# A change to a kernel

A Trainium2 kernel in raw Bass. Each change is traced through the code before it is run; then its result is given, and at the end why.

## The inputs

From the reference program:

~~~python
D_MODEL = 1024
BATCH = 1
SEQ = 256
DEPTH = 2
GRID_W = 64
CTX_LEN = 256
HEAD_DIM = 64
BRANCH_WIDTH = D_MODEL // 2
N_BRANCH = 4
DIFF_HEADS = BRANCH_WIDTH // (2 * HEAD_DIM)
NA_HEADS = BRANCH_WIDTH // HEAD_DIM
NA_KH = 8
NA_KW = 16
GQA_Q_HEADS = BRANCH_WIDTH // HEAD_DIM
GQA_KV_HEADS = 2
SWA_Q_HEADS = BRANCH_WIDTH // HEAD_DIM
SWA_KV_HEADS = 2
SWA_WINDOW = 128
Q_BLOCK = 128
D_FF = ((8 * D_MODEL // 3 + 255) // 256) * 256
FFN_RES_WEIGHT = 0.5
ROPE_THETA = 10000.0
NORM_EPS = 1e-6
N_MOD = 9
kernel_name = "hybrid_gated_branch_dit_block"
_drawn_inputs = setup_inputs
def setup_inputs(seed: int = 0) -> dict:
    key = jax.random.key(seed)
    ks = jax.random.split(key, 20)
    _, in_width = _segments()
    f32 = jnp.float32
    def w(k, shape, fan_in, mult=1.0):
        return jax.random.normal(k, shape, f32) * (mult * fan_in ** -0.5)
    def gain(k, shape):
        return 1.0 + 0.05 * jax.random.normal(k, shape, f32)
    return {
        "x": jax.random.normal(ks[0], (BATCH, SEQ, D_MODEL), f32),
        "c": jax.random.normal(ks[1], (BATCH, D_MODEL), f32),
        "ctx": jax.random.normal(ks[2], (BATCH, CTX_LEN, D_MODEL), f32),
        "c_ctx": jax.random.normal(ks[3], (D_MODEL,), f32),
        "w_mod": w(ks[4], (DEPTH, D_MODEL, N_MOD * D_MODEL), D_MODEL, 0.5),
        "b_mod": 0.02 * jax.random.normal(ks[5], (DEPTH, N_MOD * D_MODEL), f32),
        "norm_gain": gain(ks[6], (DEPTH, 6, D_MODEL)),
        "ffn_w_gate": w(ks[7], (DEPTH, 2, D_MODEL, D_FF), D_MODEL),
        "ffn_w_up": w(ks[8], (DEPTH, 2, D_MODEL, D_FF), D_MODEL),
        "ffn_w_down": w(ks[9], (DEPTH, 2, D_FF, D_MODEL), D_FF),
        "w_in": w(ks[10], (DEPTH, D_MODEL, in_width), D_MODEL),
        "w_branch": w(ks[11], (DEPTH, N_BRANCH, BRANCH_WIDTH, D_MODEL), BRANCH_WIDTH),
        "w_out": w(ks[12], (DEPTH, D_MODEL, D_MODEL), D_MODEL),
        "diff_lambda": 0.1 * jax.random.normal(ks[13], (DEPTH, 4, HEAD_DIM), f32),
        "diff_subln": gain(ks[14], (DEPTH, 2 * HEAD_DIM)),
        "na_bias": 0.1 * jax.random.normal(ks[15], (DEPTH, NA_HEADS, 2 * NA_KH - 1, 2 * NA_KW - 1), f32),
        "qk_norm": gain(ks[16], (DEPTH, 2, HEAD_DIM)),
        "sink": 0.5 * jax.random.normal(ks[17], (DEPTH, SWA_Q_HEADS), f32),
    }
def setup_inputs(seed=0):
    import zlib
    import numpy as np
    out = dict(_drawn_inputs(seed))
    spreads = {}
    factors = {'diff_lambda': 4.549,
     'diff_subln': 2.866,
     'na_bias': 32.311,
     'qk_norm': 8.0,
     'sink': 63.607}
    for name, (base, spread) in spreads.items():
        noise = np.random.default_rng([zlib.crc32(name.encode()), seed]).standard_normal(out[name].shape)
        drawn = base * np.exp(spread * noise) if base else spread * noise
        out[name] = jnp.asarray(drawn.astype(out[name].dtype))
    for name, factor in factors.items():
        out[name] = (out[name] * factor).astype(out[name].dtype)
    return out
~~~

## The kernel

This version passes the check below. Parts that the changes do not touch are left out, as marked.

~~~python
import math
from contextlib import ExitStack
import numpy as np
import concourse.bass as bass
from concourse import mybir
F32 = mybir.dt.float32
F32R = mybir.dt.float32r
ALU = mybir.AluOpType
ACT = mybir.ActivationFunctionType
AX = mybir.AxisListType
P = 128
D = 1024
DEPTH = 2
S_X = 256
S_C = 256
S_ALL = S_X + S_C
GRID_W = 64
HD = 64
KT = D // P
BW = D // 2
BT = BW // P
FF = ((8 * D // 3 + 255) // 256) * 256
FT = FF // P
# ... lines 24 to 32 left out
SLOTS = 4
EXTRA = 2
AHEAD = 2
HEAD = 6
JOINS = (0, 0, 1, 2, 3, 4)
H_PARTS = 4
DOWN_K = (6, 5, 6, 5)
# ... lines 40 to 63 left out
    at, after = MOD_FIRST * KT, {}
# ... lines 65 to 83 left out
    at, starts = 0, {}
# ... lines 85 to 110 left out
        self.sem, self.base = sem, base
    def at(self, k):
        return self.base + k
# ... lines 114 to 116 left out
    def new(self, name, total):
        if name not in self.sems:
            self.sems[name] = self.ctx.enter_context(self.nc.semaphore(name))
            self.counts[name] = 0
        s = Signal(self.sems[name], self.counts[name])
        self.counts[name] += total
        return s
def past(k):
    return not isinstance(k, int) or k > 0
# ... lines 126 to 128 left out
def build(nc, tokens, small, cond, weights, mods_first, mods, na_rows, h_kept, c_kept, out, stop=None):
    STARTS, N_UNITS = unit_starts()
    SLOT_OF, USE_OF, FREE_AT = unit_places()
    WIDTHS = [DOWN_K[u % 4] if name.startswith("down") else 8 for layer in range(DEPTH) for name, count in layer_units(layer) for u in range(count)]
    with ExitStack() as ctx:
# ... lines 134 to 138 left out
        KB = 1024
        at = 0
# ... lines 141 to 143 left out
        w_high = [place(f"w_high{i}", [8, P], F32R, at + 4 * KB * i) for i in range(SLOTS)]; at += 16 * KB
        u_high = place("u_high", [KT, S_ALL], F32R, at)
        u_low = place("u_low", [KT, S_ALL], F32R, at + 16 * KB)
# ... lines 147 to 153 left out
        post = place("post", [3 * DEPTH, KT, 2], F32, at); at += 3 * DEPTH * KT * 8
        c_pad = place("c_pad", [KT, MOD_PAD], F32, at); at += KT * MOD_PAD * 4
        sq = place("sq", [2, S_ALL], F32, at); at += 4 * KB
# ... lines 157 to 168 left out
        hid_high = place("hid_high", [FT, S_ALL], F32R, big)
        hid_low = place("hid_low", [FT, S_ALL], F32R, big + 44 * KB)
# ... lines 171 to 192 left out
        silu_g = place("silu_g", [2, S_ALL], F32, acc_at)
        hid = place("hid", [2, S_ALL], F32, acc_at + 4 * KB)
        sq_y = place("sq_y", [2, S_ALL], F32, acc_at)
        hy = place("hy", [2, S_ALL], F32, acc_at + 4 * KB)
# ... lines 197 to 199 left out
        ps = ctx.enter_context(nc.psum_tensor("ps", [P, 8, 512], F32))
# ... lines 201 to 212 left out
        signals = Signals(nc, ctx)
# ... lines 214 to 226 left out
        high_made = signals.new("weights_high_made", 0)
        low_made = signals.new("weights_low_made", 0)
        used = signals.new("weights_used", 0)
# ... lines 230 to 234 left out
        def fetch(sp, n):
            s, width = SLOT_OF[n], WIDTHS[n]
            if FREE_AT[n] > 0:
                sp.wait_ge(used.sem, FREE_AT[n])
# ... lines 239 to 244 left out
        def split_high(act, n):
            s, width = SLOT_OF[n], WIDTHS[n]
            act.wait_ge(landed[s].sem, USE_OF[n] * 16)
            act.activation(w_high[s][:, 0:width], raw[s][:, 0:width], ACT.Copy).then_inc(high_made.sem, 1)
        def split_low(dve, n):
            s, width = SLOT_OF[n], WIDTHS[n]
            dve.wait_ge(high_made.sem, n + 1)
            dve.tensor_tensor(w_low[s][:, 0:width], raw[s][:, 0:width],
                              w_high[s][:, 0:width], ALU.subtract).then_inc(low_made.sem, 1)
        def product_high(pe, n, n0, outs, x_high, x_low, first=True, before=None):
            s = SLOT_OF[n]
            pe.wait_ge(high_made.sem, n + 1)
            for o, terms in outs:
                for a, (w, x) in enumerate(terms):
                    if before:
                        before(x)
                    pe.matmul(o, w_high[s][:, w], x_high(x), start=first and a == 0, stop=False)
                    pe.matmul(o, w_high[s][:, w], x_low(x), start=False, stop=False)
        def product_low(pe, n, n0, outs, x_high, last=True):
            s = SLOT_OF[n]
            pe.wait_ge(low_made.sem, n + 1)
            for o, terms in outs:
# ... lines 267 to 272 stand in the diff
        def split_next(act_or_dve, f, n, n0):
            if n + AHEAD < N_UNITS:
                f(act_or_dve, n + AHEAD)
        c_silu = signals.new("c_silu", 1)
# ... lines 277 to 292 left out
        def mod_copy(act, k):
# ... lines 294 to 296 left out
            act.activation(mod_row[:, :], ps[:, mod_bank(k), 0:P], ACT.Copy).then_inc(mod_copied.sem, 1)
        def mod_turn(pe, k):
            pe.wait_ge(mod_copied.sem, k + 1)
            pe.matmul(ps[:, mod_bank(k), S_X:S_X + 4], mod_row[:, :], sm("pick"), start=True, stop=True).then_inc(mod_turned.sem, 1)
# ... lines 301 to 306 left out
        def mod_tile(dve, q):
# ... lines 308 to 314 left out
            for s in range(2):
                done = dve.tensor_tensor_reduce(out=ps[:, 4 + 2 * s:6 + 2 * s].rearrange("p a b -> p (a b)"), in0=mod_raw[i % MOD_SLOTS][:, :], in1=c_all[:, s],
                                                scale=1.0, scalar=b_mod[:, tile, s:s + 1], op0=ALU.mult, op1=ALU.add,
# ... lines 318 to 333 left out
        def segments(T):
            return [(0, 0, S_X)] + ([(1, S_X, S_ALL)] if T > S_X else [])
# ... lines 336 to 338 left out
        def root(act, of, into, steps, scale):
            act.activation(into, of, ACT.Ln, scale=scale, bias=eps[:, 0:1]).then_inc(steps.sem, 1)
            act.wait_ge(steps.sem, steps.at(1))
            act.activation(into, into, ACT.Exp, scale=-0.5).then_inc(steps.sem, 1)
# ... lines 343 to 348 stand in the diff
                self.summed = signals.new("norm_summed", 3)
                self.y_root = signals.new("y_rstd", 2)
                self.power_steps = signals.new("power_steps", 4)
                self.h_root = signals.new("h_rstd", 2)
# ... lines 353 to 357 left out
                self.ready = signals.new("u_ready", KT)
            def tensor(self, pe):
# ... lines 360 to 364 left out
                pe.wait_ge(r.squared.sem, r.squared.at(KT))
                pe.matmul(ps[:, 7, 0:T], ones[:, :], sq[:, 1, 0:T], start=False, stop=True).then_inc(self.summed.sem, 1)
# ... lines 367 to 380 left out
            def scalar(self, act):
# ... lines 382 to 389 left out
                for k in range(KT):
                    act.wait_ge(self.scaled.sem, self.scaled.at(k + 1))
                    if past(k - 1):
                        act.wait_ge(self.ready.sem, self.ready.at(k - 1))
# ... lines 394 to 398 left out
                    act.activation(u_high[:, k, 0:T], sq[:, k % 2, 0:T], ACT.Copy).then_inc(self.high.sem, 1)
                    if k < 2:
                        split_high(act, self.n0 + HEAD - 2 + k)
            def vector(self, dve):
                T = self.T
                mods_known(dve, (self.shift + KT) // KT)
                for s in range(2):
                    d = dve.scalar_tensor_tensor(out=pre[:, 3 * self.l + self.j, :, s], in0=mod[:, self.shift + KT:self.shift + 2 * KT, s], scalar=1.0,
                                                 in1=gain_of[self.l][:, 2 * self.j], op0=ALU.add, op1=ALU.mult)
                d.then_inc(self.derived.sem, 1)
                r, R, steps = rstd[:, 0, 0:T], rstd[:, 1, 0:T], self.power_steps
                def scale_y(k):
                    dve.tensor_tensor(y[:, k, 0:T], y[:, k, 0:T], r, ALU.mult).then_inc(self.y_scaled.sem, 1)
                def add_y(k):
                    dve.wait_ge(self.y_scaled.sem, self.y_scaled.at(k + 1))
# ... lines 414 to 420 stand in the diff
                scale_y(0)
                dve.wait_ge(self.summed.sem, self.summed.at(3))
                dve.wait_ge(steps.sem, steps.at(1))
                dve.scalar_tensor_tensor(out=ssq[:, 0:T], in0=ps[:, 3, 0:T], scalar=2.0, in1=ssq[:, 0:T],
                                         op0=ALU.mult, op1=ALU.add).then_inc(steps.sem, 1)
                dve.wait_ge(steps.sem, steps.at(2))
                dve.tensor_tensor(ssq[:, 0:T], ssq[:, 0:T], r, ALU.mult).then_inc(steps.sem, 1)
                dve.wait_ge(steps.sem, steps.at(3))
                dve.tensor_tensor(power[:, 0:T], power[:, 0:T], ssq[:, 0:T], ALU.add).then_inc(steps.sem, 1)
# ... lines 430 to 433 left out
                for k in range(KT):
                    dve.wait_ge(self.h_ready.sem, self.h_ready.at(k + 1))
                    if past(k - 1):
                        dve.wait_ge(self.whole.sem, self.whole.at(k - 1))
                    dve.tensor_tensor(tmp[:, k % 2, 0:T], h[:, k, 0:T], R, ALU.mult).then_inc(self.scaled.sem, 1)
                    if 1 <= k < KT - 1:
                        scale_y(k + 1)
                    if k:
                        low(k - 1)
                    if k < KT - 1:
                        add_y(k + 1)
                low(KT - 1)
                for n in range(self.n0 + AHEAD, self.n0 + HEAD):
                    split_low(dve, n)
# ... lines 448 to 453 stand in the diff
                        pe.wait_ge(made.sem, made.at(k + 1))
                        for e in range(HEAD - 2):
                            turn(e, k, x)
                    if k == 0:
                        pe.wait_ge(high_made.sem, self.n0 + HEAD - 1)
                    if k == 1:
                        pe.wait_ge(high_made.sem, self.n0 + HEAD)
                    for x in (u_high, u_low):
                        turn(HEAD - 2, k, x)
                    if k:
                        for x in (u_high, u_low):
# ... lines 465 to 475 stand in the diff
                self.copied = signals.new("power_copied", 1)
                self.h_root = signals.new("h_rstd", 2)
                self.derived = signals.new("pre_derived", KT)
# ... lines 479 to 481 left out
                self.ready = signals.new("u_ready", KT)
# ... lines 483 to 491 left out
            def head(self, pe, banks, W):
                def turn(e, k, x):
                    pe.matmul(ps[:, banks[e], 0:W], w_high[SLOT_OF[self.n0 + e]][:, k], x[:, k, 0:W], start=k == 0 and x is u_high, stop=False)
                for k in range(KT):
                    if k < KT - 1:
                        mod_first_product(pe, k + 1)
                    for made, x in ((self.high, u_high), (self.ready, u_low)):
                        pe.wait_ge(made.sem, made.at(k + 1))
                        for e in range(2):
                            if k == 0:
                                pe.wait_ge(high_made.sem, self.n0 + e + 1)
# ... lines 503 to 505 left out
                    for e in range(2, HEAD):
                        if JOINS[e] == k:
                            pe.wait_ge(high_made.sem, self.n0 + e + 1)
# ... lines 509 to 511 left out
            def scalar(self, act):
                act.wait_ge(c_loaded.sem, 16)
                act.wait_ge(ones_set.sem, ones_set.at(3))
                act.activation(c_pad[:, :, 0:2], smv("c", pattern="p (k s) -> p k s", s=2), ACT.Silu).then_inc(c_silu.sem, 1)
                load_ln_exp(act)
                for k in range(KT):
# ... lines 518 to 521 left out
                    act.activation(sq[:, k % 2], h[:, k], ACT.Square).then_inc(self.squared.sem, 1)
# ... lines 523 to 525 left out
                for k in range(KT):
                    act.wait_ge(self.scaled.sem, self.scaled.at(k + 1))
                    act.wait_ge(self.derived.sem, self.derived.at(k + 1))
                    if past(k - 1):
                        act.wait_ge(self.ready.sem, self.ready.at(k - 1))
# ... lines 531 to 535 left out
                    act.activation(u_high[:, k], sq[:, k % 2], ACT.Copy).then_inc(self.high.sem, 1)
# ... lines 537 to 545 left out
                for s in range(2):
                    act.activation(c_all[:, s], c_all[:, s], ACT.Silu).then_inc(c_made.sem, 1)
            def vector(self, dve):
                for k in range(KT):
                    dve.wait_ge(self.squared.sem, self.squared.at(k + 1))
                    if k == 0:
                        dve.tensor_copy(ssq[:, :], sq[:, 0]).then_inc(self.added.sem, 1)
                    else:
                        dve.wait_ge(self.added.sem, self.added.at(k))
                        dve.tensor_tensor(ssq[:, :], ssq[:, :], sq[:, k % 2], ALU.add).then_inc(self.added.sem, 1)
                dve.wait_ge(self.summed.sem, self.summed.at(1))
                dve.wait_ge(self.h_root.sem, self.h_root.at(1))
                dve.tensor_copy(power[:, :], ps[:, 7]).then_inc(self.copied.sem, 1)
                dve.wait_ge(early_loaded.sem, 16)
                dve.wait_ge(self.h_root.sem, self.h_root.at(2))
                def scale(k):
                    if past(k - 1):
                        dve.wait_ge(self.whole.sem, self.whole.at(k - 1))
                    dve.tensor_tensor(tmp[:, k % 2], h[:, k], rstd[:, 1], ALU.mult).then_inc(self.scaled.sem, 1)
                def derive(k):
                    mod_add(dve, k)
                    dve.wait_ge(mod_added.sem, k + 1)
                    dve.tensor_scalar(pre[:, 0, k], mod[:, KT + k], 1.0, gain_of[0][:, 0, k:k + 1], ALU.add, ALU.mult).then_inc(self.derived.sem, 1)
# ... lines 569 to 571 left out
                for k in range(KT):
                    dve.wait_ge(self.high.sem, self.high.at(k + 1))
                    dve.tensor_tensor(u_low[:, k], sq[:, k % 2], u_high[:, k], ALU.subtract).then_inc(self.ready.sem, 1)
# ... lines 575 to 578 left out
                    if 1 <= k <= HEAD:
# ... lines 580 to 582 left out
                for l in range(DEPTH):
# ... lines 584 to 586 left out
                    dve.tensor_tensor(prod, dl[:, :, 0], dl[:, :, 1], ALU.mult).then_inc(st.sem, 1)
                    dve.wait_ge(st.sem, st.at(5 * l + 1))
                    dve.tensor_reduce(lam[:, l, 0:2], prod, AX.X, ALU.add).then_inc(st.sem, 1)
                    dve.tensor_scalar(lam[:, l, 6:7], smv("subln", l, DEPTH), 1.0 - lam_init, None, ALU.mult).then_inc(st.sem, 1)
                    dve.wait_ge(self.lam_exp.sem, self.lam_exp.at(l + 1))
                    dve.tensor_tensor(lam[:, l, 4:5], lam[:, l, 3:4], lam[:, l, 2:3], ALU.subtract).then_inc(st.sem, 1)
                    dve.wait_ge(st.sem, st.at(5 * l + 4))
                    dve.tensor_scalar(lam[:, l, 5:6], lam[:, l, 4:5], -lam_init, None, ALU.add).then_inc(st.sem, 1)
        class Hidden(Stage):
# ... lines 596 to 601 stand in the diff
            def bank(self, i, f, g):
                return 6 + g if i == 1 and f == 0 else 2 * f + g
            def tensor(self, pe):
                def two_tiles(i):
                    for e, unit in enumerate(self.units):
                        n0 = self.n0 + e
                        n = n0 + len(self.units) * i
                        f, g = unit
                        if g == 0 and past(2 * i + f - 1) and n >= self.n0 + HEAD:
# ... lines 611 to 616 stand in the diff
                self.norm.head(pe, [self.bank(e // len(self.units), *self.units[e % len(self.units)]) for e in range(HEAD)], self.T)
                repeat(FT // 2, two_tiles)
            def scalar(self, act):
                def two_tiles(i):
                    for e, unit in enumerate(self.units):
                        n0 = self.n0 + e
                        n = n0 + len(self.units) * i
                        if n - self.n0 + AHEAD >= HEAD:
# ... lines 625 to 628 left out
                repeat(FT // 2, two_tiles)
            def finish(self, act, i, e):
                unit, n = self.units[e], self.n0 + e + len(self.units) * i
                if unit[1] == 0:
# ... lines 633 to 638 stand in the diff
                def two_tiles(i):
                    for e, unit in enumerate(self.units):
                        n0 = self.n0 + e
                        n = n0 + len(self.units) * i
                        if n - self.n0 + AHEAD >= HEAD:
# ... lines 644 to 662 stand in the diff
        class Result(Stage):
            def result_signals(self, layer, j):
                self.l, self.j = layer, j
                self.final = (layer, j) == (DEPTH - 1, 2)
                crossed = 0 if self.final else KT
                self.derived = signals.new("post_derived", 1)
                self.squared = signals.new("y_squared", KT)
                self.squares = signals.new("y_squares_added", KT - 1)
                self.copied = signals.new("y_copied", KT)
                self.gain_squared = signals.new("scaled_y_squared", crossed)
                self.energies = signals.new("scaled_y_squares_added", crossed)
# ... lines 674 to 679 stand in the diff
                for s in range(2):
                    d = dve.scalar_tensor_tensor(out=post[:, 3 * self.l + self.j, :, s], in0=mod[:, g:g + KT, s],
                                                 scalar=1.0 if self.j == 1 else 0.5, in1=gain_of[self.l][:, 2 * self.j + 1],
                                                 op0=ALU.mult, op1=ALU.mult)
                d.then_inc(self.derived.sem, 1)
                if self.j == 1:
                    dve.wait_ge(h_back.sem, 16 * (self.l + 1))
            def take(self, act, m, b):
                T = self.T
                if m == 0:
# ... lines 690 to 698 stand in the diff
                if past(m - 1):
                    act.wait_ge(self.energies.sem, self.energies.at(m - 1))
                for s, c, d in segments(T):
                    i = act.activation(sq_y[:, b, c:d], ps[:, b, c:d], ACT.Square, scale=post[:, 3 * self.l + self.j, m, s:s + 1])
                i.then_inc(self.gain_squared.sem, 1)
            def add(self, dve, m, b):
                T = self.T
                if m < KT - 1:
                    dve.wait_ge(self.squared.sem, self.squared.at(m + 1))
                    if m == 0:
                        dve.tensor_copy(ssq[:, 0:T], sq[:, b, 0:T]).then_inc(self.squares.sem, 1)
                    else:
                        dve.wait_ge(self.squares.sem, self.squares.at(m))
                        dve.tensor_tensor(ssq[:, 0:T], ssq[:, 0:T], sq[:, b, 0:T], ALU.add).then_inc(self.squares.sem, 1)
                if self.final:
                    return
                dve.wait_ge(self.copied.sem, self.copied.at(m + 1))
                dve.tensor_tensor(hy[:, b, 0:T] if m else cross[:, 0:T], y[:, m, 0:T], h[:, m, 0:T], ALU.mult).then_inc(self.crossed.sem, 1)
# ... lines 717 to 721 left out
                dve.tensor_tensor(energy[:, 0:T], energy[:, 0:T], sq_y[:, b, 0:T], ALU.add).then_inc(self.energies.sem, 1)
                dve.wait_ge(self.crossed.sem, self.crossed.at(m + 1))
                if past(m - 1):
                    dve.wait_ge(self.crosses.sem, self.crosses.at(m - 1))
                dve.tensor_tensor(cross[:, 0:T], cross[:, 0:T], hy[:, b, 0:T], ALU.add).then_inc(self.crosses.sem, 1)
        class Down(Result):
            def __init__(self, layer, j, T, hidden):
# ... lines 729 to 735 stand in the diff
            def tensor(self, pe):
                def two_rows(i, last):
                    for e, unit in enumerate(self.units):
                        n0 = self.n0 + e
                        n = n0 + len(self.units) * i
                        r, part = unit
                        if part == 0 and past(2 * i + r - 1):
                            pe.wait_ge(self.freed.sem, self.freed.at(2 * i + r - 1))
# ... lines 744 to 749 stand in the diff
                self.rows(two_rows)
            def scalar(self, act):
                def two_rows(i, last):
                    for e, unit in enumerate(self.units):
                        n0 = self.n0 + e
                        n = n0 + len(self.units) * i
# ... lines 756 to 758 left out
                    self.finish(act, i, e)
                load_ln_exp(act)
                self.rows(two_rows)
# ... lines 762 to 769 stand in the diff
                        n0 = self.n0 + e
# ... lines 771 to 778 stand in the diff
        class Residual(Stage):
            def __init__(self, layer, j, T, result):
                self.l, self.j, self.T, self.result = layer, j, T, result
                self.summed = signals.new("y_summed", 1)
# ... lines 783 to 785 left out
            def tensor(self, pe):
# ... lines 787 to 789 left out
                pe.wait_ge(r.squared.sem, r.squared.at(KT))
                pe.matmul(ps[:, 7, 0:T], ones[:, :], sq[:, 1, 0:T], start=False, stop=True).then_inc(self.summed.sem, 1)
# ... lines 792 to 794 left out
            def vector(self, dve):
                T = self.T
                dve.wait_ge(self.y_root.sem, self.y_root.at(2))
                dve.wait_ge(self.result.copied.sem, self.result.copied.at(KT))
                def scale_y(k):
                    dve.tensor_tensor(y[:, k, 0:T], y[:, k, 0:T], rstd[:, 0, 0:T], ALU.mult).then_inc(self.y_scaled.sem, 1)
                scale_y(0)
                for k in range(KT):
# ... lines 803 to 805 left out
                    dve.tensor_tensor(h[:, k, 0:T], h[:, k, 0:T], y[:, k, 0:T], ALU.add).then_inc(self.h_ready.sem, 1)
        class Branch(Stage):
            def __init__(self, layer, index, T, norm, before):
                self.l, self.index, self.b, self.T, self.norm, self.before = layer, index, BRANCHES[index], T, norm, before
                b = self.b
                self.nk = N_K[b]
                self.tiles = BT + 2 * self.nk
# ... lines 813 to 819 stand in the diff
                self.steps = []
                for t in range(BT):
                    self.steps += [(t, q, 0, S_ALL) for q in (0, P)]
                    if T > S_X:
                        self.steps += [(t, q, S_X, S_C) for q in (S_X, S_X + P)]
                J = self.J = len(self.steps)
# ... lines 826 to 832 left out
                self.ahead = AHEAD_OF[T > S_X][index]
# ... lines 834 to 893 left out
            def carriers(self):
                keys, queries = list(range(self.nk)), list(range(self.nk, len(self.prep)))
                out, rotated = [], keys + queries if self.roped else []
                if self.before:
                    for c in range(BT):
                        turn = [i for i in rotated if min(i, BT - 1) == c] if self.b == "D" else []
                        out.append(("mix", c, turn, [] if self.normed else [i for i in keys if i + BT - self.nk == c]))
                    if not self.normed:
                        keys = []
                    if self.b == "D":
                        rotated = []
# ... lines 905 to 911 stand in the diff
            def values(self, v, tt):
                return v[:, tt, 0:self.nk * P], ps[:, tt, 0:self.nk * P]
            def score_bank(self, j):
                return 6 * (j % 2) if self.deep else 0
# ... lines 916 to 922 left out
            def out_of(self, p):
                return ps[:, 4 if self.deep else 4 + p % 2, 0:S_X]
# ... lines 925 to 932 left out
            def first_projections(self, pe):
                n1 = STARTS[self.l, "Aproj"]
                self.norm.head(pe, [self.projection_bank(u) for u in range(HEAD)], self.projection_width(0))
                for u in range(self.tiles):
                    W, bank = self.projection_width(u), self.projection_bank(u)
# ... lines 938 to 944 left out
            def window_part(self, pe, w, part):
# ... lines 946 to 951 left out
                banks = 1 if self.deep and w > self.ahead else 2
                if self.before and not self.before.mix_swapped and self.ahead - 1 <= w <= self.ahead:
                    pe.wait_ge(self.before.merged.sem, self.before.merged.at(KT))
                elif w >= banks:
                    pe.wait_ge(self.taken.sem, self.taken.at(w - banks + 1))
# ... lines 957 to 981 left out
            def tensor(self, pe):
# ... lines 983 to 995 left out
                for kind, c, _, _ in self.carriers():
# ... lines 997 to 1001 left out
                    for i in self.head_items(c):
# ... lines 1003 to 1007 left out
                        W = self.prep[i][1]
                        pe.matmul(ps[:, i % 4, 0:W], pairs, sq[:, i % 2, 0:W], start=True, stop=True).then_inc(self.head_summed.sem, 1)
# ... lines 1010 to 1048 left out
                def sub_sum(p):
# ... lines 1050 to 1052 left out
                    pe.matmul(ps[:, 4 + p % 2, S_X:2 * S_X], ones[:, :], sq[:, p % 2, 0:S_X], start=True, stop=True).then_inc(self.sub_summed.sem, 1)
# ... lines 1054 to 1081 left out
            def window_taken(self, act, w):
                kind, t, W = self.window[w]
                n = self.n_window + w
                act.wait_ge(used.sem, n + 1)
# ... lines 1086 to 1090 left out
            def heads_rstd(self, act):
                n = len(self.prep)
                load_ln_exp(act)
                for i in range(n):
                    act.wait_ge(self.head_summed.sem, self.head_summed.at(i + 1))
                    W = self.prep[i][1]
                    act.activation(self.rstd_of(i)[:, 0:W], ps[:, i % 4, 0:W], ACT.Ln, scale=1.0 / HD, bias=eps[:, 0:1]).then_inc(self.head_rstd.sem, 1)
                for i in range(n):
                    act.wait_ge(self.head_rstd.sem, self.head_rstd.at(i + 1))
                    r = self.rstd_of(i)[:, 0:self.prep[i][1]]
                    act.activation(r, r, ACT.Exp, scale=-0.5).then_inc(self.head_rstd.sem, 1)
            def rstd_of(self, i):
                return head_rstd[:, i] if i < 4 else rstd[:, 0]
            def head_square(self, act, i):
# ... lines 1105 to 1107 left out
                act.activation(sq[:, i % 2, 0:W], proj[:, slot, 0:W], ACT.Square).then_inc(self.head_squared.sem, 1)
            def keep_qk(self, act, i):
                slot, W, into = self.prep[i]
                if self.roped:
                    act.wait_ge(self.turned.sem, self.turned.at(i + 1))
                act.activation(into[:, 0:W], proj[:, slot, 0:W], ACT.Copy).then_inc(self.part_made.sem, 1)
            def scalar(self, act):
                b, T, J, NP = self.b, self.T, self.J, self.NP
                if not self.before:
                    n1 = STARTS[self.l, "Aproj"]
                    act.wait_ge(h_saved.sem, h_saved.at(16 * KT * (self.l + 1)))
                    for u in range(self.tiles):
                        if u + AHEAD >= HEAD:
                            split_next(act, split_high, n1 + u, n1 + u)
                        W, bank = self.projection_width(u), self.projection_bank(u)
                        act.wait_ge(used.sem, n1 + u + 1)
                        act.activation(proj[:, self.slots[u], 0:W], ps[:, bank, 0:W], ACT.Copy).then_inc(self.projected.sem, 1)
# ... lines 1125 to 1127 left out
                for tt in range(4):
                    act.wait_ge(self.v_turned.sem, self.v_turned.at(tt + 1))
                    into, of = self.values(v_all, tt)
                    act.activation(into, of, ACT.Copy).then_inc(self.v_made.sem, 1)
# ... lines 1132 to 1166 left out
                def high_of_out(p):
                    t, q, _, _ = self.steps[2 * p]
                    bank = 4 + p % 2
# ... lines 1170 to 1392 left out
            def na_after(self, w):
                if w == 0:
                    return list(range(NA_SLOTS))
                first = [j for j, step in enumerate(self.steps) if step[2] == 0]
# ... lines 1397 to 1457 left out
        for layer in range(DEPTH):
            last = layer == DEPTH - 1
            for j in range(3):
                T = S_ALL if j < 2 or not last else S_X
                norm = norms[layer, j] = Norm(layer, j, T, result) if result else Start()
# ... lines 1463 to 1475 left out
                else:
                    hidden = Hidden(layer, j, T, norm)
# ... lines 1478 to 1486 left out
        def _(sp):
            sp.dma_start(smalls[:, 0:SMALL_C], small[:, 0:SMALL_C]).then_inc(c_loaded.sem, 16)
            for i in range(H_PARTS):
                part = slice(i * KT // H_PARTS, (i + 1) * KT // H_PARTS)
# ... lines 1491 to 1501 left out
            for layer in range(DEPTH):
                for name, count in layer_units(layer):
                    for u in range(count):
# ... lines 1505 to 1529 left out
                        if layer == 0 and name[:2] in ("up", "do"):
                            if name[:2] == "up" and u == HEAD:
                                norm = norms[layer, int(name[2])]
# ... lines 1533 to 1566 left out
    seg, at = {}, 0
# ... lines 1568 to 1575 left out
def lay_out(inp):
# ... lines 1577 to 1585 left out
        for unit in units:
# ... lines 1587 to 1591 left out
    for l in range(DEPTH):
        def ffn(j):
# ... lines 1594 to 1596 left out
            units = []
            for m in range(KT):
                k0 = 0
# ... lines 1600 to 1635 left out
    part, half, fr = row // 32, row % 32 // 16, row % 16
# ... lines 1637 to 1672 left out
~~~

## The check

Each version is built for the chip and then run in the instruction-level simulator with its race detector on. The run must end, and the outputs must be finite and agree with the reference within bounds. A version can fail by a data race, a semaphore race, a deadlock, NaN or inf, wrong values, a read of memory that it has not written, or a refusal by the build. The simulator fills memory that was never written with NaN and refuses most reads of bytes that still belong to an earlier tile. The race detector takes semaphore waits and drains, with what follows from them, as order. Queue order serves between TensorE's matmuls and transposes, except in the row-tile case below; on another engine it does not order a compute instruction's write after an earlier compute instruction's read, whatever the distance. It also counts as data races, when nothing orders them, two engines on one PSUM bank and 32-partition quadrant, reads included; two matmuls from different row tiles of one tiling mode into one bank and quadrant; and two Pool instructions in which different Q7 cores both read or both write the same 16 partitions, the cores being counted from each operand's start partition. A wait on an engine's compute instruction covers its earlier compute instructions. Most reads of SBUF or PSUM bytes last written under another tensor's name are refused, padding included.

## Change 1, to the kernel above

~~~diff
--- before.py
+++ after.py
@@ -267,6 +267,14 @@
                 for a, (w, x) in enumerate(terms):
                     done = pe.matmul(o, w_low[s][:, w], x_high(x), start=False, stop=last and a == len(terms) - 1)
             done.then_inc(used.sem, 1)
+        def product_beside(pe, n, bank, terms, x, first=True, last=True):
+            s = SLOT_OF[n]
+            pe.wait_ge(high_made.sem, n + 1)
+            for a, (w, k) in enumerate(terms):
+                pe.matmul(ps[:, bank], w_high[s][:, w], x[:, k], start=first and a == 0, stop=False)
+            product_low(pe, n, n, [(ps[:, bank, 0:S_X], terms)], lambda k: x[:, k, 0:S_X], last)
+        def fold(dve, bank, into):
+            return dve.tensor_reduce(into, ps[:, bank].rearrange("p (s t) -> p t s", s=2), AX.X, ALU.add)
         def product(pe, n, n0, outs, x_high, x_low, first=True, last=True, before=None):
             product_high(pe, n, n0, outs, x_high, x_low, first, before)
             product_low(pe, n, n0, outs, x_high, last)
@@ -343,6 +351,7 @@
         class Norm(Stage):
             def __init__(self, layer, j, T, result):
                 self.l, self.j, self.T, self.result = layer, j, T, result
+                self.beside = T == S_X
                 self.n0 = STARTS[layer, "Aproj" if j == 1 else f"up{j}"]
                 self.shift = layer * MODT + 3 * j * KT
                 self.derived = signals.new("pre_derived", 1)
@@ -414,7 +423,8 @@
                     dve.tensor_tensor(h[:, k, 0:T], h[:, k, 0:T], y[:, k, 0:T], ALU.add).then_inc(self.h_ready.sem, 1)
                 def low(k):
                     dve.wait_ge(self.high.sem, self.high.at(k + 1))
-                    dve.tensor_tensor(u_low[:, k, 0:T], sq[:, k % 2, 0:T], u_high[:, k, 0:T], ALU.subtract).then_inc(self.ready.sem, 1)
+                    into = u_high[:, k, T:2 * T] if self.beside else u_low[:, k, 0:T]
+                    dve.tensor_tensor(into, sq[:, k % 2, 0:T], u_high[:, k, 0:T], ALU.subtract).then_inc(self.ready.sem, 1)
                 dve.wait_ge(self.y_root.sem, self.y_root.at(2))
                 dve.wait_ge(self.summed.sem, self.summed.at(2))
                 dve.tensor_tensor(ssq[:, 0:T], ps[:, 2, 0:T], r, ALU.mult).then_inc(steps.sem, 1)
@@ -448,6 +458,9 @@
             def head(self, pe, banks, W):
                 def turn(e, k, x):
                     pe.matmul(ps[:, banks[e], 0:W], w_high[SLOT_OF[self.n0 + e]][:, k], x[:, k, 0:W], start=k == 0 and x is u_high, stop=False)
+                if self.beside:
+                    self.head_beside(pe, banks)
+                    return
                 pe.wait_ge(high_made.sem, self.n0 + HEAD - 2)
                 for k in range(KT):
                     for made, x in ((self.high, u_high), (self.ready, u_low)):
@@ -465,11 +478,26 @@
                             turn(HEAD - 1, k - 1, x)
                 for x in (u_high, u_low):
                     turn(HEAD - 1, KT - 1, x)
+            def head_beside(self, pe, banks):
+                def turn(e, k):
+                    pe.matmul(ps[:, banks[e]], w_high[SLOT_OF[self.n0 + e]][:, k], u_high[:, k], start=k == 0, stop=False)
+                pe.wait_ge(high_made.sem, self.n0 + HEAD - 2)
+                for k in range(KT):
+                    pe.wait_ge(self.ready.sem, self.ready.at(k + 1))
+                    for e in range(HEAD - 2):
+                        turn(e, k)
+                    if k < 2:
+                        pe.wait_ge(high_made.sem, self.n0 + HEAD - 1 + k)
+                    turn(HEAD - 2, k)
+                    if k:
+                        turn(HEAD - 1, k - 1)
+                turn(HEAD - 1, KT - 1)
             def head_low(self, pe, e, bank, W):
                 product_low(pe, self.n0 + e, self.n0 + e, [(ps[:, bank, 0:W], [(k, k) for k in range(KT)])], lambda k: u_high[:, k, 0:W])
         class Start(Norm):
             def __init__(self):
                 self.l, self.j, self.T, self.result, self.n0, self.shift = 0, 0, S_ALL, None, STARTS[0, "up0"], 0
+                self.beside = False
                 self.squared = signals.new("h_squared", KT)
                 self.added = signals.new("h_squares_added", KT)
                 self.summed = signals.new("norm_summed", 1)
@@ -596,6 +624,9 @@
             def __init__(self, layer, j, T, norm):
                 self.n0, self.T, self.norm = STARTS[layer, f"up{j}"], T, norm
                 self.units, self.mods = UP_ALONE, f"up{j}" if layer == 0 else None
+                self.beside = norm.beside
+                self.gate_folded = signals.new("gate_folded", FT if self.beside else 0)
+                self.value_folded = signals.new("value_folded", FT if self.beside else 0)
                 self.silu = signals.new("silu_ready", FT)
                 self.steps = signals.new("hidden_steps", 2 * FT)
                 self.ready = signals.new("hidden_ready", FT)
@@ -611,6 +642,8 @@
                             pe.wait_ge(self.ready.sem, self.ready.at(2 * i + f - 1))
                         if n < self.n0 + HEAD:
                             self.norm.head_low(pe, n - self.n0, self.bank(i, f, g), self.T)
+                        elif self.beside:
+                            product_beside(pe, n, self.bank(i, f, g), [(k, k) for k in range(KT)], u_high)
                         else:
                             product(pe, n, n0, [(ps[:, self.bank(i, f, g), 0:self.T], [(k, k) for k in range(KT)])],
                                     lambda k: u_high[:, k, 0:self.T], lambda k: u_low[:, k, 0:self.T])
@@ -633,6 +666,10 @@
                     f = unit[0]
                     if past(2 * i + f - 1):
                         act.wait_ge(self.ready.sem, self.ready.at(2 * i + f - 1))
+                    if self.beside:
+                        act.wait_ge(self.gate_folded.sem, self.gate_folded.at(2 * i + f + 1))
+                        act.activation(silu_g[:, f, 0:self.T], silu_g[:, f, 0:self.T], ACT.Silu).then_inc(self.silu.sem, 1)
+                        return
                     act.wait_ge(used.sem, n + 1)
                     act.activation(silu_g[:, f, 0:self.T], ps[:, self.bank(i, f, 0), 0:self.T], ACT.Silu).then_inc(self.silu.sem, 1)
             def vector(self, dve):
@@ -644,19 +681,35 @@
                             split_next(dve, split_low, n, n0)
                         if e and self.units[e - 1][1] == 1:
                             self.gated(dve, i, self.units[e - 1][0], n - 1)
+                        if e and self.units[e - 1][1] == 0 and self.beside:
+                            self.fold_gate(dve, i, self.units[e - 1][0], n - 1)
                         mods_beside_unit(dve, self.mods, n - self.n0)
                     self.gated(dve, i, 1, n)
                 repeat(FT // 2, two_tiles)
+            def fold_gate(self, dve, i, f, n):
+                t = 2 * i + f
+                dve.wait_ge(used.sem, n + 1)
+                if past(t - 1):
+                    dve.wait_ge(self.steps.sem, self.steps.at(2 * (t - 2) + 1))
+                fold(dve, self.bank(i, f, 0), silu_g[:, f, 0:S_X]).then_inc(self.gate_folded.sem, 1)
             def gated(self, dve, i, f, n):
                 T, t = self.T, 2 * i + f
+                value = ps[:, self.bank(i, f, 1), 0:T]
                 dve.wait_ge(used.sem, n + 1)
+                if self.beside:
+                    if past(t - 1):
+                        dve.wait_ge(self.ready.sem, self.ready.at(t - 1))
+                    value = hid[:, f, 0:T]
+                    fold(dve, self.bank(i, f, 1), value).then_inc(self.value_folded.sem, 1)
+                    dve.wait_ge(self.value_folded.sem, self.value_folded.at(t + 1))
                 dve.wait_ge(self.silu.sem, self.silu.at(t + 1))
                 if past(t - 1):
                     dve.wait_ge(self.ready.sem, self.ready.at(t - 1))
-                dve.tensor_tensor(hid[:, f, 0:T], silu_g[:, f, 0:T], ps[:, self.bank(i, f, 1), 0:T], ALU.mult).then_inc(self.steps.sem, 1)
+                dve.tensor_tensor(hid[:, f, 0:T], silu_g[:, f, 0:T], value, ALU.mult).then_inc(self.steps.sem, 1)
                 dve.wait_ge(self.steps.sem, self.steps.at(2 * t + 1))
                 dst_h = hid_high[:, bass.ds(t, 1), 0:T].rearrange("p a t -> p (a t)")
-                dst_l = hid_low[:, bass.ds(t, 1), 0:T].rearrange("p a t -> p (a t)")
+                low = hid_high[:, bass.ds(t, 1), T:2 * T] if self.beside else hid_low[:, bass.ds(t, 1), 0:T]
+                dst_l = low.rearrange("p a t -> p (a t)")
                 dve.tensor_copy(dst_h, hid[:, f, 0:T]).then_inc(self.steps.sem, 1)
                 dve.wait_ge(self.steps.sem, self.steps.at(2 * t + 2))
                 dve.tensor_tensor(dst_l, hid[:, f, 0:T], dst_h, ALU.subtract).then_inc(self.ready.sem, 1)
@@ -674,6 +727,7 @@
                 self.crossed = signals.new("h_times_y", crossed)
                 self.crosses = signals.new("h_times_y_added", crossed and KT - 1)
                 self.freed = self.copied if self.final else self.gain_squared
+                self.source = ps
             def gains(self, dve):
                 g = self.l * MODT + (3 * self.j + 2) * KT
                 mods_known(dve, g // KT)
@@ -690,9 +744,9 @@
                     act.wait_ge(self.derived.sem, self.derived.at(1))
                 if past(m - 1):
                     act.wait_ge(self.squares.sem, self.squares.at(m - 1))
-                act.activation(sq[:, b, 0:T], ps[:, b, 0:T], ACT.Square).then_inc(self.squared.sem, 1)
+                act.activation(sq[:, b, 0:T], self.source[:, b, 0:T], ACT.Square).then_inc(self.squared.sem, 1)
                 for s, c, d in segments(T):
-                    i = act.activation(y[:, m, c:d], ps[:, b, c:d], ACT.Copy, scale=post[:, 3 * self.l + self.j, m, s:s + 1])
+                    i = act.activation(y[:, m, c:d], self.source[:, b, c:d], ACT.Copy, scale=post[:, 3 * self.l + self.j, m, s:s + 1])
                 i.then_inc(self.copied.sem, 1)
                 if self.final:
                     return
@@ -729,7 +783,11 @@
                 self.n0, self.T, self.hidden = STARTS[layer, f"down{j}"], T, hidden
                 self.units, self.mods = DOWN_ALONE, f"down{j}" if layer == 0 else None
                 self.last = self.n0 + KT // 2 * len(self.units) == N_UNITS
+                self.beside = hidden.beside
+                self.folded = signals.new("row_folded", KT if self.beside else 0)
                 self.result_signals(layer, j)
+                if self.beside:
+                    self.freed, self.source = self.folded, hy
             def rows(self, body):
                 for i in range(KT // 2):
                     body(i, self.last and i == KT // 2 - 1)
@@ -744,6 +802,9 @@
                         k0 = sum(DOWN_K[:part])
                         if i == 0 and r == 0:
                             pe.wait_ge(self.hidden.ready.sem, self.hidden.ready.at(FT if part == 3 else FT - 1))
+                        if self.beside:
+                            product_beside(pe, n, r, [(w, k0 + w) for w in range(DOWN_K[part])], hid_high, part == 0, part == 3)
+                            continue
                         product(pe, n, n0, [(ps[:, r, 0:self.T], [(w, k0 + w) for w in range(DOWN_K[part])])],
                                 lambda k: hid_high[:, k, 0:self.T], lambda k: hid_low[:, k, 0:self.T],
                                 first=part == 0, last=part == 3)
@@ -762,8 +823,17 @@
             def finish(self, act, i, e):
                 unit, n = self.units[e], self.n0 + e + len(self.units) * i
                 if unit[1] == 3:
-                    act.wait_ge(used.sem, n + 1)
+                    if self.beside:
+                        act.wait_ge(self.folded.sem, self.folded.at(2 * i + unit[0] + 1))
+                    else:
+                        act.wait_ge(used.sem, n + 1)
                     self.take(act, 2 * i + unit[0], unit[0])
+            def fold_row(self, dve, m, r, n):
+                if self.beside:
+                    dve.wait_ge(used.sem, n + 1)
+                    if past(m - 1):
+                        dve.wait_ge(self.copied.sem, self.copied.at(m - 1))
+                    fold(dve, r, hy[:, r, 0:S_X]).then_inc(self.folded.sem, 1)
             def vector(self, dve):
                 def two_rows(i, last):
                     for e, unit in enumerate(self.units):
@@ -771,8 +841,10 @@
                         n = n0 + len(self.units) * i
                         split_next(dve, split_low, n, n)
                         if e and self.units[e - 1][1] == 3:
+                            self.fold_row(dve, 2 * i + self.units[e - 1][0], self.units[e - 1][0], n - 1)
                             self.add(dve, 2 * i + self.units[e - 1][0], self.units[e - 1][0])
                         mods_beside_unit(dve, self.mods, n - self.n0)
+                    self.fold_row(dve, 2 * i + 1, 1, n)
                     self.add(dve, 2 * i + 1, 1)
                 self.gains(dve)
                 self.rows(two_rows)
@@ -813,7 +885,6 @@
                 self.deep = b != "A"
                 self.early = 2 if self.deep else 1
                 self.roped, self.normed = b != "B", b == "C"
-                self.at_once = 4 if T > S_X else 2
                 self.prep = [(BT + i, S_ALL, k_all[:, i]) for i in range(self.nk)]
                 self.prep += [(i, T, q_all[:, i]) for i in range(BT)]
                 n = len(self.prep)
@@ -905,7 +976,7 @@
                 items = keys + queries
                 n = self.ahead - (self.b == "C")
                 for g in range(self.ahead):
-                    turn = rotated[self.at_once * g:self.at_once * (g + 1)]
+                    turn = rotated[4 * g:4 * g + 4]
                     h = g - (self.b == "C")
                     out.append(("gate", g, turn, items[len(items) * h // n:len(items) * (h + 1) // n] if h >= 0 else []))
                 return out
~~~

### Trace

1. The diff, hunk by hunk:
 - `product_beside`, `fold`: a 512-column matmul of `w_high` with `x[:, k]`, then `product_low` into columns 0:256; a DVE reduce adds the two halves of a PSUM bank.
 - `Norm.beside = T == S_X`; `low(k)` then writes `u_high[:, k, 256:512]` instead of `u_low`.
 - `head` branches to `head_beside`; `Start.beside` is False.
 - `Hidden`: `gate_folded`, `value_folded` (22 each when beside); `fold_gate` into `silu_g`, a value fold into `hid`, low half into `hid_high[:, t, 256:512]`.
 - `Result.source`, `ps` by default; `Down`: `folded` (8), `freed = folded`, `source = hy`, `fold_row`.
 - `Branch`: `at_once` goes; gate turns take 4 items always.

2. Where is it active? `T = S_ALL if j < 2 or not last else S_X` gives 256 only for layer 1, j = 2. That result is `final`, so its `crossed` is 0 and `hy`, `sq_y` have no other use there. `Start` sets its own flag, so every `norm.beside` read exists.

3. Arithmetic. Columns 0:256 receive wh·xh, then wl·xh; columns 256:512 receive wh·xl. `rearrange("p (s t) -> p t s", s=2)` gives [128, 256, 2], and reducing X yields the same three terms as before. Operand order is that of `dve.tensor_reduce(lam[:, l, 0:2], prod, AX.X, ALU.add)`. There is one PSUM input and the output is F32 in SBUF, which is legal on VectorE. The matmul is 512 fp32 columns, one bank, the limit the Trainium skill's PSUM page gives.

4. Flags. In `product_beside`, `start=first and a == 0` is on a full 512-column matmul, so both halves are overwritten and their bits set; later ones add. In the head, `start=k == 0` does the same. For down, only part 0 starts. Does the missing `stop` on columns 256:512 matter? The Trainium skill's PSUM page states that `last_mm` behaves as no flag and that a synchronised mid-group read is allowed. On the chip it closes.

5. Who writes `u_high[:, k, 256:512]`? DVE does, after `high.at(k + 1)`, and it increments `ready`. `head_beside` waits `self.ready.at(k + 1)`, which covers the Copy into 0:256 as well, because DVE waited on `high` first. Can DVE overwrite while earlier PE products read u_high? The norm chain passes `summed.at(3)`, incremented by PE after the previous stage's products, before `scaled` and `high`. It closes.

6. Head banks. e = 0..5 gives 0, 1, 2, 3, 6, 7, with the units in f, g order that the loops imply. Banks 2 and 3 are read by DVE for the power steps and bank 7 feeds the roots; R depends on those, `scaled` on R, `ready` on `scaled`. For `high_made`, k = 0 waits HEAD-1 before unit 4, and k = 1 waits HEAD before unit 5's first matmul. `turn(HEAD - 1, k - 1)` plus the trailing call covers k = 0..7 once.

7. Hidden, tiles 0 and 1. The gate fold waits `used` n + 1, the increment after `product_low`, covering the earlier matmuls. It writes `silu_g[f]`; act waits `gate_folded.at(t + 1)`, applies Silu in place and increments `silu`. The value fold writes `hid[f]`, waits `value_folded.at(t + 1)` and `silu.at(t + 1)`, then multiplies in place. At first use, `silu_g` and `hid` alias `sq_y` and `hy`; the sums over `energy` and `cross` precede `summed.at(3)`, which DVE waited for. The unseen PE waits for those sums are unchanged.

8. Tile 10, f = 0. `fold_gate` waits `steps.at(17)`, the product of tile 8 (2·8 + 1), so `silu_g[0]` has been read. The value fold waits `ready.at(9)`, the subtract of tile 8, so `hid[0]` is free. PE's gate of tile 10 waits `ready.at(9)`, after both folds of tile 8, so banks 0 and 1 are free. Tile 4 waits `ready.at(3)`, which covers tile 2 in banks 6 and 7. Tile 3 waits `ready.at(2)`, covering tile 1 in banks 2 and 3. Tile 21 waits `ready.at(20)`. Act reads no PSUM here any more.

9. Can act's new wait deadlock with `split_low`? DVE at offset m first runs split_low of m + 2, which waits for act's split_high of m + 2, then folds gate m - 1. If act finished gate m - 1 before that split, a cycle would result. The call in `Hidden.scalar` is in lines left out. In `Down.scalar`, `self.finish(act, i, e)` stands at the indentation of the `for`, so it is the trailing call after a loop that must finish units one step late. Four missing lines in Hidden fit the same split, `if e`, finish, finish. With that lag act splits m + 2 before finishing m - 1, and no cycle forms. The Hidden lines themselves remain unseen.

10. Hidden low half. `hid_high` is [22, 512], so 256:512 is inside. The high copy and the subtract write both halves under `hid_high`, and `ready` follows the subtract. Down waits `ready.at(FT - 1)` for parts 0 to 2, whose k reaches 16, and FT for part 3. Full `hid_high[:, k]` reads are therefore written bytes under the right name.

11. Down rows. Row 0 writes bank 0 after tile 20 is done, and bank 1 was tile 20's value bank. Row m waits `freed.at(m - 1)`, that is `folded` of row m - 2, the only PSUM reader. `fold_row` waits `used` of part 3, then `copied.at(m - 1)`: act's Square and Copy of row m - 2 have read `hy[b]`. For m = 0, `hy` overlays `hid`; `used` of part 3 follows `ready.at(FT)`, so hid's last reads are done. Act waits `folded.at(m + 1)` and reads `hy[:, b, 0:256]`, exactly the bytes written under that name.

12. Order in Down. DVE at e = 4 splits, folds row 2i, then `add` waits `squared`; act's lagged finish needs `folded` first, and it comes first. Row 2i + 1 folds after the loop, ahead of its `add`, and act's trailing finish matches. For m = 7, `copied.at(6)` is row 5's, already issued; `add` skips m = 7 as before. No cycle.

13. Branch. `rotated[4 * g:4 * g + 4]` is the form that T = 512 already took; for a T = 256 branch the turns come earlier, and items wait on `turned`, so coverage only grows. How `turn` uses its banks and temporaries is in lines left out, as is `AHEAD_OF`. A wait there on a later `keep_qk` would be the remaining danger; no printed line shows one.

14. No new SBUF tensor is placed and three semaphore names are added. Same-engine read-after-write is waited on through `value_folded` and `steps`. No fault appears in the printed lines. The riskiest new access is act reading `hy` over former `hid` bytes, closed by `folded.at(m + 1)`; next comes the act/DVE handshake of step 9. The forecast is a pass, with some weight on deadlock through unseen lines.

Verdict before the run: it passes the check (chance of passing: 80 in 100).

### Result

The version passed the check. It also gave the right result on a Trainium2 chip.

## Why change 1 passed

A near version was refused by the build:

~~~text
AssertionError: tensor_tensor: in0 and in1 cannot both be in PSUM; an instruction reads at most one non-scalar input from PSUM (copy one to SBUF first)
  line 128, in repeat: body(i)
  line 685, in two_tiles: self.fold_gate(dve, i, self.units[e - 1][0], n - 1)
  line 694, in fold_gate: fold(dve, self.bank(i, f, 0), silu_g[:, f, 0:S_X]).then_inc(self.gate_folded.sem, 1)
  line 277, in fold: return dve.tensor_tensor(into, ps[:, bank, 0:S_X], ps[:, bank, S_X:S_ALL], ALU.add)
~~~

From that version to this one (the hunks that bear on the fault; 5 others are left out):

~~~diff
--- before.py
+++ after.py
@@ -275,5 +275,5 @@
             product_low(pe, n, n, [(ps[:, bank, 0:S_X], terms)], lambda k: x[:, k, 0:S_X], last)
         def fold(dve, bank, into):
-            return dve.tensor_tensor(into, ps[:, bank, 0:S_X], ps[:, bank, S_X:S_ALL], ALU.add)
+            return dve.tensor_reduce(into, ps[:, bank].rearrange("p (s t) -> p t s", s=2), AX.X, ALU.add)
         def product(pe, n, n0, outs, x_high, x_low, first=True, last=True, before=None):
             product_high(pe, n, n0, outs, x_high, x_low, first, before)
~~~

The place most likely to break was `fold`: it must add two halves of one PSUM bank on VectorE. The near version did that with `dve.tensor_tensor(into, ps[:, bank, 0:S_X], ps[:, bank, S_X:S_ALL], ALU.add)`, and the build stopped with "in0 and in1 cannot both be in PSUM", reached from `fold_gate`. The rule is in the message and also on the Trainium skill's PSUM page: a VectorE instruction takes at most one tensor input from PSUM, and a second one reads as zeros on the chip.

The passing version has one input, `ps[:, bank].rearrange("p (s t) -> p t s", s=2)`, reduced over X, the length-2 innermost dimension. That gives column t plus column 256 + t.

The other hunks between the two versions are not printed. In the passing version the row fold writes `hy`. The order there is kept by `dve.wait_ge(self.copied.sem, self.copied.at(m - 1))` before `hy[:, r, 0:S_X]` is rewritten, by act's wait on `folded` before it reads `self.source`, and by `self.freed, self.source = self.folded, hy`, which lets TensorE refill the bank once DVE has folded it. The near version's build ended in `fold_gate`, so it says nothing about the order of the row fold.

The trace in hindsight. The forecast was right. Step 3 decided it: "There is one PSUM input", F32 output in SBUF. Steps 8 and 11 correctly recount the bank, `silu_g`, `hid` and `hy` reuse.

Step 6 took the head's bank order from "the loops imply", since `UP_ALONE` is not printed. Step 7 rested on unseen waits for the sums over `energy` and `cross`. Step 9 inferred act's one-unit lag in `Hidden.scalar` from four left-out lines. Step 13 left the turns of `carriers` and `AHEAD_OF` open. The pass settles the doubts of steps 9 and 13 for the checked program: no deadlock and no race was reported.

To carry over. When a change makes VectorE combine two parts of a PSUM bank, count the tensor inputs that lie in PSUM: one rearranged input to a reduce is legal, two inputs to `tensor_tensor` are not. If the result moves to SBUF, check that the bank's release and the buffer's reuse each wait on the right reader.
